# A change to a kernel

A Trainium2 kernel in Tile. Each change is traced through the code before it is run; then its result is given, and at the end why.

## The inputs

From the reference program:

~~~python
D_MODEL = 2048
BATCH = 1
SEQ = 512
DEPTH = 1
N_META = 16
EPS = 1e-6
MLA_HEADS = 16
Q_LORA = 512
KV_LORA = 512
QK_NOPE = 128
QK_ROPE = 64
V_HEAD = 128
ROPE_THETA = 10000.0
Q_BLOCK = 128
SSM_WIDTH = 1024
SSM_GROUP = 16
SSM_GROUPS = SSM_WIDTH // SSM_GROUP
SSM_STATE = 64
DT_MIN = 1e-3
DT_MAX = 1e-1
N_BRANCH = 2
D_FF = -(-8 * D_MODEL // (3 * 256)) * 256
OFF_Q = Q_LORA
OFF_KV = OFF_Q + KV_LORA
OFF_KR = OFF_KV + QK_ROPE
OFF_U = OFF_KR + SSM_WIDTH
IN_WIDTH = OFF_U + N_BRANCH * D_MODEL
kernel_name = "hybrid_mla_s5_gated_block"
~~~

## The kernel

This version passes the check below. Parts that the changes do not touch are left out, as marked.

~~~python
from contextlib import ExitStack
import numpy as np
import concourse.bacc as _bacc
import concourse.bass as bass
import concourse.tile as tile
from concourse import mybir
from concourse.bass_utils import run_bass_kernel_spmd
F32 = mybir.dt.float32
R = mybir.dt.float32r
BF = mybir.dt.bfloat16
I32 = mybir.dt.int32
AF = mybir.ActivationFunctionType
ALU = mybir.AluOpType
AX = mybir.AxisListType
P = 128
D = 2048
KT = 16
META = 16
SEQ = 512
T = META + SEQ
HT = T // 2
HEADS = 16
NFT = 44
NCH = 11
EPS = 1e-6
SCALE = (128 + 64) ** -0.5
NEG = -1.0e30
CL = 8
NC_ = T // CL
BP = 8
BG = 16
def _cols(w):
    k, m = w.shape
    nt, nb = m // P, k // 1024
    a = w.reshape(nb, 8, P, nt, P).transpose(3, 0, 2, 1, 4)
    return a.reshape(nt * nb, P, 1024)
def _prep(i):
    f = lambda n: np.asarray(i[n])
    x = f("x")[0]
    w_in = f("w_in")[0]
    h = np.concatenate([f("meta_tokens"), x], axis=0)
    xT = np.ascontiguousarray(h.T).reshape(KT, P, T)
    wq = f("w_q_up")[0].reshape(512, HEADS, 192)
    wkv = f("w_kv_up")[0].reshape(512, HEADS, 256)
    kt4 = lambda w: w.reshape(4, P, -1).transpose(1, 0, 2).reshape(P, -1)
    kr = w_in[:, 1024:1088]
    x1, x2 = kr[:, :32], kr[:, 32:]
    blocks = [
        _cols(w_in[:, 1088:2112]),
        _cols(w_in[:, 512:1024]),
        _cols(np.concatenate([x1, x2, x2, x1], axis=1)),
        _cols(w_in[:, 0:512]),
        _cols(w_in[:, 2112:6208]),
    ]
    for hd in range(HEADS):
        if hd % 4 == 0:
            a = wq[:, hd:hd + 4, 128:160].reshape(512, P)
            b = wq[:, hd:hd + 4, 160:192].reshape(512, P)
            blocks.append(np.concatenate([kt4(a), kt4(b)], axis=1)[None])
        blocks.append(np.concatenate([kt4(wkv[:, hd, :128]), kt4(wq[:, hd, :128])], axis=1)[None])
        if hd % 2 == 0:
            blocks.append(kt4(wkv[:, hd:hd + 2, 128:].reshape(512, 256))[None])
    blocks.append(_cols(f("w_attn_proj")[0]))
    gl = np.stack([_cols(f("w_glu_val")[0]), _cols(f("w_glu_gate")[0])], axis=1)
    blocks.append(gl.reshape(32, P, 1024))
    blocks.append(_cols(f("w_out")[0]))
    g = _cols(f("w_ffn_gate")[0]).reshape(NFT, 2, P, 1024)
    u = _cols(f("w_ffn_up")[0]).reshape(NFT, 2, P, 1024)
    gu = np.concatenate([g, u], axis=1)
    dn = f("w_ffn_down")[0].reshape(NCH, 4, P, 8, 2, P).transpose(0, 3, 2, 4, 1, 5).reshape(NCH, 8, P, 1024)
# ... lines 71 to 80 left out
    st = lambda v: v.reshape(32, 2, 64).transpose(1, 2, 0).reshape(P, 32)
# ... lines 82 to 85 left out
    def ct(v):
        c = v.transpose(0, 2, 1).reshape(32, 2, 64, 16).transpose(1, 2, 0, 3)
        o = np.zeros((2, 64, 32, 48), v.dtype)
        o[..., :16] = c
        o[0, :, :, 16:32] = c[0]
        o[1, :, :, 32:48] = c[1]
        return o.reshape(P, 32, 48)
# ... lines 93 to 97 left out
    half = 32
# ... lines 99 to 101 left out
    cs = np.stack([np.tile(cos, (4, 1)), np.tile(sin, (4, 1))], axis=1)
    kcs = np.concatenate([cos, cos, -sin, sin], axis=0)
# ... lines 104 to 109 left out
class Stream:
    RAW, HL, AHEAD = 3, 3, 2
    def __init__(self, nc, pool, ap):
        self.nc, self.pool, self.ap, self.n = nc, pool, ap, ap.shape[0]
        self.raw, self.hl = {}, {}
        self.nd = self.ns = self.cur = 0
    def load(self, upto):
        while self.nd < min(upto, self.n):
            b = self.nd
            t = self.pool.tile([P, 1024], F32, tag="wraw", name=f"wraw{b}", bufs=self.RAW)
            self.nc.sync.dma_start(t, self.ap[b])
            self.raw[b] = t
            self.nd += 1
    def split(self, upto):
        while self.ns < min(upto, self.n):
            b = self.ns
            self.load(b + 1)
            w = self.raw.pop(b)
            hi = self.pool.tile([P, 1024], R, tag="whi", name=f"whi{b}", bufs=self.HL)
            lo = self.pool.tile([P, 1024], R, tag="wlo", name=f"wlo{b}", bufs=self.HL)
            self.nc.scalar.activation(hi, w, AF.Copy)
            self.nc.vector.tensor_tensor(lo, w, hi, op=ALU.subtract)
            self.hl[b] = (hi, lo)
            self.ns += 1
    def use(self):
        b = self.cur
        self.cur += 1
        self.split(b + 1 + self.AHEAD)
        self.load(b + 1 + self.AHEAD + self.RAW)
        return self.hl.pop(b)
def build(tc, A, out):
    nc = tc.nc
    ctx = ExitStack()
    with ctx:
        sp = ctx.enter_context(tc.tile_pool(name="sp", bufs=1))
        pp = ctx.enter_context(tc.tile_pool(name="pp", bufs=1, space=bass.MemoryType.PSUM))
        dp = ctx.enter_context(tc.tile_pool(name="dp", bufs=1, space=bass.MemoryType.DRAM))
        ctx.enter_context(tc.manual_schedule())
        _emit(nc, sp, pp, dp, A, out)
def _emit(nc, sp, pp, dp, A, out):
    PE, ACT, DVE, POOL = nc.tensor, nc.scalar, nc.vector, nc.gpsimd
    cnt = [0]
    def sb(shape, dt, tag, bufs=1):
        cnt[0] += 1
        return sp.tile(shape, dt, tag=tag, name=f"{tag}_{cnt[0]}", bufs=bufs)
    BANKS = {"A": 2, "B": 2, "D": 1, "Q": 1, "V": 1}
    def ps(shape, tag):
        cnt[0] += 1
        return pp.tile(shape, F32, tag=tag, name=f"ps{tag}_{cnt[0]}", bufs=BANKS[tag])
    def ev(n=T, dt=F32):
        return sb([P, T], dt, "ev", bufs=3)[:, :n]
    def mm(o, l, r, start, stop):
        PE.matmul(o, lhsT=l, rhs=r, start=start, stop=stop)
    def hilo(hi, lo, src):
        ACT.activation(hi, src, AF.Copy)
        DVE.tensor_tensor(lo, src, hi, op=ALU.subtract)
    def tt(o, a, b, op, eng=DVE):
        eng.tensor_tensor(o, a, b, op=op)
    def stt(o, a, s, b, op0, op1):
        DVE.scalar_tensor_tensor(o, a, s, b, op0=op0, op1=op1)
    def ts(o, a, s1, s2, op0, op1=None):
        if op1 is None:
            DVE.tensor_scalar(o, a, s1, None, op0=op0)
        else:
            DVE.tensor_scalar(o, a, s1, s2, op0=op0, op1=op1)
    MUL, ADD, SUB = ALU.mult, ALU.add, ALU.subtract
    st = Stream(nc, sp, A["wst"])
    ud = dp.tile([1024, CL, NC_], F32, name="ud")
    yd = dp.tile([1024, CL, 64], F32, name="yd")
    kd = dp.tile([16, 64, CL, 16], F32, name="kd")
    sg = dp.tile([32, P, SEQ], F32, name="sg")
    gv = sb([P, 56], F32, "gv")
    nc.sync.dma_start(gv, A["gains"])
    ones = sb([P, P], F32, "ones")
    POOL.memset(ones, 1.0)
    bg_gen = [None]
    def bg(n=1):
        for _ in range(n):
            if bg_gen[0] is None:
                return
            try:
                next(bg_gen[0])
            except StopIteration:
                bg_gen[0] = None
    def dense(X, nk, outs, after=None):
        for b0 in range(0, nk, 8):
            hi, lo = st.use()
            for k in range(8):
                kt = b0 + k
                wh, wl = hi[:, k * P:(k + 1) * P], lo[:, k * P:(k + 1) * P]
                xt = X[kt]
                for o, c0, c1 in outs:
                    mm(o, wh, xt[:, 0, c0:c1], kt == 0, False)
                for o, c0, c1 in outs:
                    mm(o, wh, xt[:, 1, c0:c1], False, False)
                for o, c0, c1 in outs:
                    mm(o, wl, xt[:, 0, c0:c1], False, kt == nk - 1)
            bg()
            if after is not None:
                after()
    def sumsq(acc, src, first, n):
        if first:
            ACT.activation(acc[:, :n], src, AF.Square)
        else:
            q = ev(n)
            ACT.activation(q, src, AF.Square)
            tt(acc[:, :n], acc[:, :n], q, ADD, POOL)
    def rstd_of(acc, n, dim, dst, tags=("Q", "V")):
        cuts = [(0, n)] if n <= 512 else [(0, HT), (HT, T)]
        v = ev(n)
        for (a, b), tg in zip(cuts, tags):
            p = ps([P, 512], tg)
            mm(p[:, :b - a], ones, acc[:, a:b], True, True)
            ts(v[:, a:b], p[:, :b - a], 1.0 / dim, EPS, MUL, ADD)
        y = dst[:, :n]
        ACT.activation(y, v, AF.Abs_reciprocal_sqrt)
        tt(v, v, y, MUL)
        tt(v, v, y, MUL)
        ts(v, v, -0.5, 1.5, MUL, ADD)
        tt(y, y, v, MUL)
# ... lines 230 to 244 left out
    acc = sb([P, T], F32, "acc")
    rstd_x = sb([P, T], F32, "rstd")
    n = []
    for k in range(KT):
# ... lines 249 to 260 left out
        n.append(t)
    def evac_u(j, outs):
        u = ev()
        uv = u.rearrange("p (s c) -> p c s", s=CL)
        for o, c0, c1 in outs:
            r = rstd_x[:, c0:c1].rearrange("p (c s) -> p c s", s=CL)
            tt(uv[:, c0 // CL:c1 // CL], o.rearrange("p (c s) -> p c s", s=CL), r, MUL)
        POOL.dma_start(ud[j * P:(j + 1) * P].rearrange("f s c -> f (s c)"), u)
    def halves(tag0, tag1):
        return [(ps([P, 512], tag0)[:, :HT], 0, HT), (ps([P, 512], tag1)[:, :HT], HT, T)]
# ... lines 271 to 284 left out
    def cmul(o_re, o_im, a_re, a_im, b_re, b_im, t1, t2):
        tt(t1, a_re, b_re, MUL)
        tt(t2, a_im, b_im, MUL)
        tt(o_re, t1, t2, SUB)
        tt(t1, a_re, b_im, MUL)
        tt(t2, a_im, b_re, MUL)
        tt(o_im, t1, t2, ADD)
    MAGIC = 12582912.0
    def ssm():
        prm = sb([P, 3, 32], F32, "sprm")
        POOL.dma_start(prm, A["sprm"])
        lr, li, ls = prm[:, 0], prm[:, 1], prm[:, 2]
        w = sb([P, 16, 32], F32, "sw")
        wi = sb([P, 32], I32, "swi")
        yield
        def exp_(dst, x):
            xc, kf, r, e = w[:, 12], w[:, 13], w[:, 14], w[:, 15]
            ts(xc, x, 88.0, -87.0, ALU.min, ALU.max)
            ts(kf, xc, 1.4426950408889634, MAGIC, MUL, ADD)
            ts(kf, kf, -MAGIC, None, ADD)
            stt(r, kf, -0.693359375, xc, MUL, ADD)
            stt(r, kf, 2.12194440e-4, r, MUL, ADD)
            ts(e, r, 1.0 / 5040, None, MUL)
            for c in (1.0 / 720, 1.0 / 120, 1.0 / 24, 1.0 / 6, 0.5, 1.0):
                stt(e, e, c, r, ADD, MUL)
            ts(e, e, 1.0, None, ADD)
            ts(wi, kf, 127.0, 8388608.0, ADD, MUL)
            tt(e, e, wi.bitcast(F32), MUL)
            stt(dst, x, -87.0, e, ALU.is_ge, MUL)
        step, rr, th = w[:, 0], w[:, 1], w[:, 2:4]
        exp_(step, ls)
        yield
        tt(rr, lr, step, MUL)
        exp_(rr, rr)
        yield
        tt(w[:, 2], li, step, MUL)
        ts(w[:, 3], w[:, 2], 8.0, None, MUL)
        q, a, z = w[:, 4:6], w[:, 6:8], w[:, 8:10]
        sn, co, tA = w[:, 10:12], w[:, 12:14], w[:, 14:16]
        ts(q, th, 0.6366197723675814, MAGIC, MUL, ADD)
        ts(q, q, -MAGIC, None, ADD)
        stt(a, q, -1.5703125, th, MUL, ADD)
        stt(a, q, -4.837512969970703125e-4, a, MUL, ADD)
        stt(a, q, -7.54978995489188216e-8, a, MUL, ADD)
        ts(z, q, 0.25, MAGIC, MUL, ADD)
        ts(z, z, -MAGIC, None, ADD)
        stt(q, z, -4.0, q, MUL, ADD)
        tt(z, a, a, MUL)
        yield
        ts(sn, z, 1.0 / 362880, None, MUL)
        for c in (-1.0 / 5040, 1.0 / 120, -1.0 / 6):
            stt(sn, sn, c, z, ADD, MUL)
        stt(sn, sn, 1.0, a, ADD, MUL)
        ts(co, z, -1.0 / 3628800, None, MUL)
        for c in (1.0 / 40320, -1.0 / 720, 1.0 / 24, -0.5):
            stt(co, co, c, z, ADD, MUL)
        ts(co, co, 1.0, None, ADD)
        stt(tA, q, -1.0, q, MUL, ALU.max)
        ts(z, tA, -1.0, 1.0, MUL, ADD)
        ts(tA, tA, -1.0, 2.0, MUL, ADD)
        tt(q, q, tA, MUL)
        cs_, sn_ = w[:, 6:8], w[:, 2:4]
        yield
        tt(tA, sn, z, MUL)
        tt(sn_, co, q, MUL)
        tt(sn_, sn_, tA, ADD)
# ... lines 351 to 360 left out
        tt(pw[:, 1, :, 1], rr, sn_[:, 0], MUL)
        t1 = w[:, 8:12].rearrange("p a b -> p (a b)")
        t2 = w[:, 12:16].rearrange("p a b -> p (a b)")
        yield
        for m in (1, 2, 4):
            bc = lambda i: pw[:, i, :, m:m + 1].to_broadcast([P, 32, m])
            v1 = t1[:, :32 * m].rearrange("p (a b) -> p a b", b=m)
            v2 = t2[:, :32 * m].rearrange("p (a b) -> p a b", b=m)
            cmul(pw[:, 0, :, m + 1:2 * m + 1], pw[:, 1, :, m + 1:2 * m + 1],
                 pw[:, 0, :, 1:m + 1], pw[:, 1, :, 1:m + 1], bc(0), bc(1), v1, v2)
        tt(e8[:, 2], rr, rr, MUL)
        tt(e8[:, 2], e8[:, 2], e8[:, 2], MUL)
        tt(e8[:, 2], e8[:, 2], e8[:, 2], MUL)
        yield
        cf = sb([P, 2, 32], F32, "scf")
        nr, den, s1 = w[:, 8], w[:, 9], w[:, 10]
        ab_re, ab_im = pw[:, 0, :, 1], pw[:, 1, :, 1]
        ts(nr, ab_re, -1.0, None, ADD)
        tt(den, lr, lr, MUL)
        tt(s1, li, li, MUL)
# ... lines 381 to 387 left out
        tt(s1, nr, li, MUL)
        tt(cf[:, 1], cf[:, 1], s1, SUB)
        tt(cf[:, 1], cf[:, 1], den, MUL)
        yield
        for b in range(4):
            j0, g0 = b * BP, b * BG
            js = slice(j0, j0 + BP)
            Bt = sb([P, 2, BP, 16], F32, "sw")
            POOL.dma_start(Bt, A["sb"][:, :, js])
            Ct = sb([P, 2, BP, 48], F32, "sC")
            POOL.dma_start(Ct, A["sc"][:, :, js])
            Dg = sb([P, BG * 16], F32, "sK")
            POOL.dma_start(Dg, A["sd"][:, g0 * 16:(g0 + BG) * 16])
            U = sb([P, BG, NC_], F32, "U")
            for i in range(CL):
                POOL.dma_start(U[i * 16:(i + 1) * 16],
                               ud[g0 * 16:(g0 + BG) * 16, CL - 1 - i].rearrange("(g p) c -> p g c", p=16))
            yield
            T1 = sb([P, 2 * T], F32, "T1")
            T2 = sb([P, 2 * T], F32, "T2")
            cfb = lambda i: cf[:, i, js].unsqueeze(2).to_broadcast([P, BP, 48])
            c1 = T1[:, :BP * 48].rearrange("p (a b) -> p a b", b=48)
            c2 = T1[:, 512:512 + BP * 48].rearrange("p (a b) -> p a b", b=48)
            c3 = T2[:, :BP * 48].rearrange("p (a b) -> p a b", b=48)
            tt(c1, Ct[:, 0], cfb(0), MUL)
            tt(c2, Ct[:, 1], cfb(1), MUL)
            tt(c1, c1, c2, SUB)
            tt(c2, Ct[:, 0], cfb(1), MUL)
            tt(c3, Ct[:, 1], cfb(0), MUL)
            stt(Ct[:, 1], c2, -1.0, c3, MUL, SUB)
            DVE.tensor_copy(Ct[:, 0], c1)
            yield
            BL = sb([P, 2, BP, CL * 16], F32, "ssA")
            def expand(dst, src, k0, sign):
                pws = lambda i: pw[:, i, js, k0:k0 + CL].unsqueeze(3).to_broadcast([P, BP, CL, 16])
                sv = lambda i: src[:, i, :, 0:16].unsqueeze(2).to_broadcast([P, BP, CL, 16])
                d4 = lambda i: dst[:, i].rearrange("p j (s q) -> p j s q", q=16)
                f4 = lambda t: t[:, :BP * CL * 16].rearrange("p (j s q) -> p j s q", s=CL, q=16)
                a1, a2 = f4(T1), f4(T2)
                op_re, op_im = (SUB, ADD) if sign > 0 else (ADD, SUB)
                tt(a1, sv(0), pws(0), MUL)
                tt(a2, sv(1), pws(1), MUL)
                tt(d4(0), a1, a2, op_re)
                yield
                tt(a1, sv(1), pws(0), MUL)
                tt(a2, sv(0), pws(1), MUL)
                tt(d4(1), a1, a2, op_im)
                yield
            yield from expand(BL, Bt, 0, 1)
            yield
            pk = ps([P, 512], "Q")
            for j in range(BP):
                o = pk[:, j * 32:(j + 1) * 32]
                mm(o, BL[:, 0, j], Ct[:, 0, j, 16:48], True, False)
                mm(o, BL[:, 1, j], Ct[:, 1, j, 16:48], False, True)
            tt(Dg, pk[:, :BG * 16], Dg, ADD)
            for i in range(CL):
                POOL.dma_start(kd[:, g0:g0 + BG, i], Dg[i * 16:(i + 1) * 16].rearrange("p (g o) -> p g o", o=16))
            yield
            BT = sb([P, BP, 2, P], F32, "ssB")
            for j in range(0, BP, 2):
                pt = ps([P, 4, P], "B")
                for i in range(4):
                    PE.transpose(pt[:, i], BL[:, i % 2, j + i // 2], ident)
                ACT.activation(BT[:, j:j + 2].rearrange("p a b c -> p (a b) c"), pt, AF.Copy)
                yield
            ER = sb([P, 4, BP, NC_], F32, "ER")
            er, ei = ER[:, 0], ER[:, 2]
            POOL.memset(er[:, :, 0], 1.0)
            POOL.memset(ei[:, :, 0], 0.0)
            POOL.memset(ER[:, 3, :, 0], 0.0)
            DVE.tensor_copy(er[:, :, 1], e8[:, 0, js])
            DVE.tensor_copy(ei[:, :, 1], e8[:, 1, js])
            DVE.tensor_copy(ER[:, 3, :, 1:], e8[:, 2, js].unsqueeze(2).to_broadcast([P, BP, NC_ - 1]))
            m = 1
            while m + 1 < NC_:
                k = min(m, NC_ - 1 - m)
                v = lambda t: t[:, :BP * k].rearrange("p (a b) -> p a b", b=k)
                bc = lambda t: t[:, :, m:m + 1].to_broadcast([P, BP, k])
                cmul(er[:, :, m + 1:m + 1 + k], ei[:, :, m + 1:m + 1 + k], er[:, :, 1:1 + k], ei[:, :, 1:1 + k],
                     bc(er), bc(ei), v(T1), v(T2))
                m += k
                yield
            ts(ER[:, 1], ER[:, 2], -1.0, None, MUL)
            yield
            E3 = ER.rearrange("p a j c -> p a (j c)")
            V = sb([P, 2, T], F32, "v")
            W = sb([P, 2, T], F32, "w")
            m1 = T1.rearrange("p (a b) -> p a b", a=2)
            m2 = T2.rearrange("p (a b) -> p a b", a=2)
            for h in range(2):
                pS = ps([P, 2, 512], "D")
                for jl in range(4):
                    j = h * 4 + jl
                    for g2 in range(2):
                        for ri in range(2):
                            mm(pS[g2 * 64:(g2 + 1) * 64, ri, jl * NC_:(jl + 1) * NC_],
                               BT[:, j, ri, g2 * 64:(g2 + 1) * 64], U[:, 2 * j + g2], True, True)
                yield
                h0, h1 = h * HT, (h + 1) * HT
                S = pS[:, :, :HT]
                tt(m1[:, :, :HT], S, E3[:, 0:1, h0:h1].to_broadcast([P, 2, HT]), MUL)
                tt(m2[:, :, :HT], S[:, ::-1], E3[:, 2:0:-1, h0:h1], MUL)
                tt(V[:, :, h0:h1], m1[:, :, :HT], m2[:, :, :HT], ADD)
                yield
            for ri in range(2):
                DVE.tensor_tensor_scan(W[:, ri], E3[:, 3], V[:, ri], 0.0, op0=MUL, op1=ADD)
            yield
            tt(m1, W, E3[:, 0:1].to_broadcast([P, 2, T]), MUL)
            tt(m2, W[:, ::-1], E3[:, 1:3], MUL)
            yield
            tt(V, m1, m2, ADD)
            X4 = V.rearrange("p a (j c) -> p a j c", c=NC_)
            TT = sb([P, BG, P], F32, "ssB")
            POOL.memset(TT, 0.0)
            for i in range(CL):
                s = CL - 1 - i
                POOL.dma_start(TT[i * 16:(i + 1) * 16, :, s * 16:],
                               kd[:, g0:g0 + BG, 0:i + 1].rearrange("p g t o -> p g (t o)"))
            yield
            CLt = sb([P, 2, BP, P], F32, "ssA")
            yield from expand(CLt, Ct, 1, -1)
            yield
            Y = sb([P, BG, 64], F32, "T1")
            pys = [ps([P, BP, 64], "V"), ps([P, BP, 64], "Q")]
            for j in range(BP):
                for g2 in range(2):
                    r0, o = g2 * 64, pys[g2][:, j]
                    mm(o, TT[:, 2 * j + g2], U[:, 2 * j + g2, 2:66], True, False)
                    for ri in range(2):
                        mm(o, CLt[r0:r0 + 64, ri, j], X4[r0:r0 + 64, ri, j, 1:65], False, ri == 1)
                if j == 3:
                    yield
            for g2 in range(2):
                ACT.activation(Y[:, g2::2], pys[g2], AF.Copy)
            yield
            for t in range(CL):
                POOL.dma_start(yd[g0 * 16:(g0 + BG) * 16, t].rearrange("(g p) c -> p g c", p=16),
                               Y[t * 16:(t + 1) * 16])
            yield
    kvl = sb([P, 4, T], F32, "ssA")
    acc_kv = sb([P, T], F32, "acc")
    for j in range(4):
        o = halves("A", "B")
        dense(n, KT, o)
        for p, c0, c1 in o:
            tt(kvl[:, j, c0:c1], p, rstd_x[:, c0:c1], MUL)
        sumsq(acc_kv, kvl[:, j], j == 0, T)
    KS = sb([P, 2, T], R, "KS")
    o = halves("A", "B")
    dense(n, KT, o)
    kcs = ev()
    POOL.dma_start(kcs, A["kcs"])
    kr = ev()
    for p, c0, c1 in o:
        tt(kr[:, c0:c1], p, rstd_x[:, c0:c1], MUL)
    tt(kr, kr, kcs, MUL)
    krs = ev()
    POOL.dma_start(krs[0:64], kr[64:128])
    tt(kr[0:64], kr[0:64], krs[0:64], ADD)
    hilo(KS[0:64, 0], KS[0:64, 1], kr[0:64])
    POOL.dma_start(KS[64:128], KS[0:64])
    rs = ev()
    def normed(raw, acc_, nn, gcol, tag0):
        r = ev(nn)
        rstd_of(acc_, nn, 512, r)
        res = []
        for k in range(4):
            t = ev(nn)
            stt(t, raw[k], gv[:, gcol + k:gcol + k + 1], r, MUL, MUL)
            o_ = sb([P, 2, nn], R, f"H{tag0 + k}")
            hilo(o_[:, 0], o_[:, 1], t)
            res.append(o_)
        return res
    kvn = normed([kvl[:, k] for k in range(4)], acc_kv, T, 52, 4)
    q2 = [sb([P, 2, SEQ], F32, t) for t in ("v", "w")]
    ql = [q2[k // 2][:, k % 2] for k in range(4)]
    acc_q = sb([P, T], F32, "acc")
    bg_gen[0] = ssm()
    for j in range(4):
        p = ps([P, 512], "A")
        dense(n, KT, [(p, META, T)])
        tt(ql[j], p, rstd_x[:, META:], MUL)
        sumsq(acc_q, ql[j], j == 0, SEQ)
    qn = None
    for j in range(32):
        p = ps([P, 512], "A")
        dense(n, KT, [(p, META, T)], bg)
        if j == 0:
            qn = normed(ql, acc_q, SEQ, 48, 0)
        e = ev(SEQ)
        tt(e, p, rstd_x[:, META:], MUL)
        ACT.activation(e, e, AF.Sigmoid)
        POOL.dma_start(sg[j], e)
    bg(10 ** 6)
    raw = {}
    for tag, h0, c in (("ssA", 0, 4), ("ssB", 4, 4), ("T1", 8, 2), ("T2", 10, 2), ("v", 12, 2), ("w", 14, 2)):
        t = sb([P, c, SEQ], F32, tag)
        for i in range(c):
            raw[h0 + i] = t[:, i]
    cs = sb([P, 2, SEQ], F32, "sC")
    POOL.dma_start(cs, A["cs"][:, :, META:])
    QS = sb([P, 2, SEQ], R, "U")
    pt01 = sb([P, 2, 4, P], R, "S10")
    pt23a = sb([P, 2, 4, P], R, "S11")
    pt23b = sb([P, 2, 4, P], R, "S12")
    ptm = sb([16, 2, 4, P], R, "S13")
    POOL.memset(pt01[:, :, 0].bitcast(F32), 0.0)
    POOL.memset(pt23b[:, :, 0].bitcast(F32), 0.0)
    PB = [sb([P, 2, T], F32, "S14"), sb([P, 2, T], F32, "S15")]
    qt, kt_, vt, rope4 = {}, {}, {}, {}
    stats = sb([P, 4, 16], F32, "stats")
    def up_rope(grp):
        hi, lo = st.use()
        pab = [ps([P, 512], "A") for _ in range(2)]
        for i in range(2):
            for k in range(4):
                c = (i * 4 + k) * P
                wh, wl = hi[:, c:c + P], lo[:, c:c + P]
                mm(pab[i], wh, qn[k][:, 0], k == 0, False)
                mm(pab[i], wh, qn[k][:, 1], False, False)
                mm(pab[i], wl, qn[k][:, 0], False, k == 3)
        r4 = sb([P, 4, SEQ], R, "ER")
        c_, s_ = cs[:, 0], cs[:, 1]
        a0, b0, a1, b1 = ev(SEQ), ev(SEQ), ev(SEQ), sb([P, SEQ], F32, "acc")
        tt(a0, pab[0], c_, MUL)
        tt(a1, pab[0], s_, MUL)
        tt(b0, pab[1], s_, MUL)
        tt(b1, pab[1], c_, MUL)
        tt(a0, a0, b0, SUB)
        hilo(r4[:, 0], r4[:, 2], a0)
        tt(a1, a1, b1, ADD)
        hilo(r4[:, 1], r4[:, 3], a1)
        rope4[grp] = r4
    def load_qs(h):
        r4, i = rope4[h // 4], h % 4
        for c in range(4):
            POOL.dma_start(QS[c * 32:(c + 1) * 32, h % 2], r4[i * 32:(i + 1) * 32, c])
    wkq = {}
    def up_k(h):
        wkq[h] = st.use()
        hi, lo = wkq[h]
        t = sb([P, 2, T], R, f"S{2 + h % 2}")
        for c0, c1 in ((0, HT), (HT, T)):
            p = ps([P, 512], "A")[:, :HT]
            for k in range(4):
                wh, wl = hi[:, k * P:(k + 1) * P], lo[:, k * P:(k + 1) * P]
                mm(p, wh, kvn[k][:, 0, c0:c1], k == 0, False)
                mm(p, wh, kvn[k][:, 1, c0:c1], False, False)
                mm(p, wl, kvn[k][:, 0, c0:c1], False, k == 3)
            hilo(t[:, 0, c0:c1], t[:, 1, c0:c1], p)
        kt_[h] = t
    def up_q(h):
        hi, lo = wkq.pop(h)
        t = sb([P, 2, SEQ], R, f"S{h % 2}")
        p = ps([P, 512], "A")
        for k in range(4):
            c = (4 + k) * P
            wh, wl = hi[:, c:c + P], lo[:, c:c + P]
            mm(p, wh, qn[k][:, 0], k == 0, False)
            mm(p, wh, qn[k][:, 1], False, False)
            mm(p, wl, qn[k][:, 0], False, k == 3)
        hilo(t[:, 0], t[:, 1], p)
        qt[h] = t
    KB = [(0, META)] + [(META + P * i, META + P * (i + 1)) for i in range(4)]
    def up_v(pr):
        hi, lo = st.use()
        base = 4 + 3 * (pr % 2)
        tm = sb([16, 2, 256], R, f"S{base + 2}")
        ta = [sb([P, 2, 2, 256], R, f"S{base + i}") for i in range(2)]
        vt[pr] = (tm, ta)
        for grp in ((1, 2), (3, 4), (0,)):
            p = ps([P, 2, 256], "A")
            for i, kb in enumerate(grp):
                a, b = KB[kb]
                o = p[:b - a, i]
                for k in range(4):
                    wh, wl = hi[:, k * 256:(k + 1) * 256], lo[:, k * 256:(k + 1) * 256]
                    mm(o, kvn[k][:, 0, a:b], wh, k == 0, False)
                    mm(o, kvn[k][:, 1, a:b], wh, False, False)
                    mm(o, kvn[k][:, 0, a:b], wl, False, k == 3)
            if grp[0]:
                t = ta[grp[0] // 2]
                hilo(t[:, :, 0], t[:, :, 1], p)
            else:
                hilo(tm[:, 0], tm[:, 1], p[:16, 0])
    def scores(h, i):
        kend = META + P * (i + 1)
        q_, k_, qs = qt[h], kt_[h], QS[:, h % 2, i * P:(i + 1) * P]
        qc = slice(i * P, (i + 1) * P)
        if i < 3:
            p = ps([P, 512], "B")
            cuts = [(0, max(kend, 256), p)]
            view = p[:, :kend]
        else:
            p = ps([P, 2, 512], "D")
            cuts = [(0, HT, p[:, 0]), (HT, T, p[:, 1])]
            view = p[:, :, :HT]
        for a, b, o in cuts:
            o_ = o[:, :b - a]
            mm(o_, q_[:, 0, qc], k_[:, 0, a:b], True, False)
            mm(o_, q_[:, 0, qc], k_[:, 1, a:b], False, False)
            mm(o_, q_[:, 1, qc], k_[:, 0, a:b], False, False)
            mm(o_, qs, KS[:, 0, a:b], False, False)
            diag = b >= kend
            mm(o_, qs, KS[:, 1, a:b], False, not diag)
            if diag:
                c = kend - P - a
                mm(o[:, c:c + P], identb, mask, False, True)
        P_ = PB[i // 2][:, i % 2]
        if i < 3:
            Pv = P_[:, :kend]
        else:
            Pv = P_.rearrange("p (a b) -> p a b", a=2)
        s = stats[:, i]
        mx, nb, sm, rc = s[:, 0:1], s[:, 1:2], s[:, 2:3], s[:, 3:4]
        DVE.tensor_reduce(mx, view, axis=AX.X if i < 3 else AX.XY, op=ALU.max)
        ts(nb, mx, -SCALE, None, MUL)
        ACT.activation(Pv, view, AF.Exp, bias=nb, scale=SCALE, accum_out=sm)
        DVE.reciprocal(rc, sm)
        ts(P_[:, :kend], P_[:, :kend], rc, None, MUL)
    def pblk(i, kb):
        a, b = KB[kb]
        return PB[i // 2][:, i % 2, a:b]
    def tr(dst, lst, lo_, hi_, rows=P):
        p = ps([P, 4, P], "Q")
        for pos, i, kb in lst:
            PE.transpose(p[:rows, pos], pblk(i, kb), ident)
        hilo(dst[:rows, 0, lo_:hi_], dst[:rows, 1, lo_:hi_], p[:rows, lo_:hi_])
    pvt = {}
    def pv(h, pair):
        if pair == 0:
            pvt[h] = ps([P, 512], "V")
        o = pvt[h][:, pair * 256:(pair + 1) * 256]
        tm, ta = vt[h // 2]
        c = slice((h % 2) * P, (h % 2) * P + P)
        fl = lambda t, x, a: t[:, x, a:a + 2].rearrange("p a b -> p (a b)")
        items = [(tm[:, 0, c], tm[:, 1, c], fl(ptm, 0, 2 * pair), fl(ptm, 1, 2 * pair))]
        srcs = [(1, pt01, 2), (2, pt01, 0)] if pair == 0 else \
            [(1, pt23a, 0), (2, pt23a, 2), (3, pt23b, 2), (4, pt23b, 0)]
        for kb, t, a in srcs:
            v_ = ta[(kb - 1) // 2]
            items.append((v_[:, (kb - 1) % 2, 0, c], v_[:, (kb - 1) % 2, 1, c], fl(t, 0, a), fl(t, 1, a)))
        for n_, (vh, vl, ph, pl) in enumerate(items):
            mm(o, vh, ph, n_ == 0, False)
            mm(o, vh, pl, False, False)
            mm(o, vl, ph, False, n_ == len(items) - 1)
        if pair == 1:
            ACT.activation(raw[h], pvt.pop(h), AF.Copy)
    for i in range(-1, HEADS + 1):
        c, s, u = i - 1, i, i + 1
        hc, hs, hu = c >= 0, 0 <= s < HEADS, u < HEADS
        if hc:
            tr(pt01, [(1, 1, 2), (2, 0, 1), (3, 1, 1)], 1, 4)
        if hu and u % 4 == 0:
            up_rope(u // 4)
        if hu:
            up_k(u)
            load_qs(u)
        if hc:
            tr(ptm, [(0, 0, 0), (1, 1, 0), (2, 2, 0), (3, 3, 0)], 0, 4, 16)
        if hs:
            scores(s, 0)
            scores(s, 1)
        if hc:
            tr(pt23a, [(0, 2, 1), (1, 3, 1), (2, 2, 2), (3, 3, 2)], 0, 4)
        if hu:
            up_q(u)
        if hc:
            pv(c, 0)
            tr(pt23b, [(1, 3, 4), (2, 2, 3), (3, 3, 3)], 1, 4)
        if hs:
            scores(s, 2)
        if hu and u % 2 == 0:
            up_v(u // 2)
        if hc:
            pv(c, 1)
        if hs:
            scores(s, 3)
    def xtile(tag):
        t = sb([P, 2, SEQ], R, tag)
        return t
    at = []
    for h in range(HEADS):
# ... lines 772 to 774 left out
    def mixg(j):
        t = ev(SEQ)
        POOL.dma_start(t, sg[j])
        return t
    mr = []
    ym = []
    def pair_slot(lst, k):
        k %= 8
        if k >= 6:
            lst.append(sb([P, 2, SEQ], R, f"T{k - 5}"))
        elif k % 2 == 0:
            t = sb([P, 2, 2, SEQ], R, ("ssA", "ssB", "ER")[k // 2])
            lst.extend([t[:, 0], t[:, 1]])
    def load_y(k):
        t = ev(SEQ)
        POOL.dma_start(t, yd[k * P:(k + 1) * P].rearrange("f t c -> f (t c)"))
        g = sb([P, SEQ], F32, "acc")
        ACT.activation(g.rearrange("p (c t) -> p c t", t=CL), t.rearrange("p (t c) -> p c t", t=CL),
                       AF.Gelu_apprx_tanh)
        pair_slot(ym, k)
        hilo(ym[k][:, 0], ym[k][:, 1], g)
    nxt = mixg(0)
    for j in range(KT):
        p = ps([P, 512], "A")
        dense(at, KT, [(p, 0, SEQ)])
        s_ = nxt
# ... lines 801 to 810 left out
        pa, pb = ps([P, 512], "A"), ps([P, 512], "B")
        dense(yl, 8, [(pa, 0, SEQ)])
        dense(yl, 8, [(pb, 0, SEQ)])
        s_ = nxt
        e = sb([P, SEQ], F32, "acc")
# ... lines 816 to 824 left out
    def xres(j):
        t = ev(SEQ)
        POOL.dma_start(t, A["xT"][j][:, META:])
        return t
    acc_h = sb([P, T], F32, "acc")
# ... lines 830 to 832 left out
        p = ps([P, 512], "A")
        dense(mx_, KT, [(p, 0, SEQ)])
        s_ = nxt
# ... lines 836 to 853 left out
        pg = ps([P, 512], "A")
# ... lines 855 to 868 left out
    acc_f = sb([P, T], F32, "acc")
# ... lines 870 to 877 left out
                p = ps([P, 512], "Q" if i == 0 else "V")
# ... lines 879 to 900 left out
_INS = ["xT", "wst", "gains", "sprm", "sb", "sc", "sd", "cs", "kcs", "ident", "identb", "mask"]
def kernel(**inputs):
    arrays = _prep(inputs)
    nc = _bacc.Bacc("TRN2", target_bir_lowering=False, num_devices=1)
    aps = {k: nc.dram_tensor(f"in_{k}", arrays[k].shape, mybir.dt.from_np(arrays[k].dtype), kind="ExternalInput").ap()
           for k in _INS}
    out = nc.dram_tensor("out_0_dram", (KT, P, SEQ), F32, kind="ExternalOutput").ap()
    with tile.TileContext(nc) as tc:
        build(tc, aps, out)
    r = run_bass_kernel_spmd(nc, [{f"in_{k}": arrays[k] for k in _INS}], core_ids=[0])
    o = r.results[0]["out_0_dram"].reshape(D, SEQ)
    return np.ascontiguousarray(o.T).reshape(1, SEQ, D)
~~~

## The check

Each version is built for the chip and then run in the instruction-level simulator with its race detector on. The run must end, and the outputs must be finite and agree with the reference within bounds. A version can fail by a data race, a semaphore race, a deadlock, NaN or inf, wrong values, a read of memory that it has not written, or a refusal by the build. The simulator fills memory that was never written with NaN and refuses most reads of bytes that still belong to an earlier tile. Tile gives a tile its slot at its first write; tiles of one tag take their slots in the order in which the code first writes them, while other ready work may be reordered; a deadlock over slots is found when the kernel is built.

## Change 1, to the kernel above

~~~diff
--- before.py
+++ after.py
@@ -43,6 +43,10 @@
     wq = f("w_q_up")[0].reshape(512, HEADS, 192)
     wkv = f("w_kv_up")[0].reshape(512, HEADS, 256)
     kt4 = lambda w: w.reshape(4, P, -1).transpose(1, 0, 2).reshape(P, -1)
+    def rope(hd):
+        a = wq[:, hd:hd + 4, 128:160].reshape(512, P)
+        b = wq[:, hd:hd + 4, 160:192].reshape(512, P)
+        return np.concatenate([kt4(a), kt4(b)], axis=1)[None]
     kr = w_in[:, 1024:1088]
     x1, x2 = kr[:, :32], kr[:, 32:]
     blocks = [
@@ -53,13 +57,13 @@
         _cols(w_in[:, 2112:6208]),
     ]
     for hd in range(HEADS):
-        if hd % 4 == 0:
-            a = wq[:, hd:hd + 4, 128:160].reshape(512, P)
-            b = wq[:, hd:hd + 4, 160:192].reshape(512, P)
-            blocks.append(np.concatenate([kt4(a), kt4(b)], axis=1)[None])
+        if hd == 0:
+            blocks.append(rope(0))
         blocks.append(np.concatenate([kt4(wkv[:, hd, :128]), kt4(wq[:, hd, :128])], axis=1)[None])
         if hd % 2 == 0:
             blocks.append(kt4(wkv[:, hd:hd + 2, 128:].reshape(512, 256))[None])
+        elif hd % 4 == 3 and hd + 1 < HEADS:
+            blocks.append(rope(hd + 1))
     blocks.append(_cols(f("w_attn_proj")[0]))
     gl = np.stack([_cols(f("w_glu_val")[0]), _cols(f("w_glu_gate")[0])], axis=1)
     blocks.append(gl.reshape(32, P, 1024))
@@ -182,16 +186,20 @@
     nc.sync.dma_start(gv, A["gains"])
     ones = sb([P, P], F32, "ones")
     POOL.memset(ones, 1.0)
-    bg_gen = [None]
-    def bg(n=1):
-        for _ in range(n):
-            if bg_gen[0] is None:
-                return
+    bg_gen, credit, later = [None], [0.0], []
+    def bg(allow=3.3):
+        for item in list(later):
+            item[0] -= 1
+            if item[0] <= 0:
+                later.remove(item)
+                item[1]()
+        credit[0] = min(credit[0] + allow, allow)
+        while bg_gen[0] is not None and credit[0] > 0:
             try:
-                next(bg_gen[0])
+                credit[0] -= next(bg_gen[0])
             except StopIteration:
                 bg_gen[0] = None
-    def dense(X, nk, outs, after=None):
+    def dense(X, nk, outs):
         for b0 in range(0, nk, 8):
             hi, lo = st.use()
             for k in range(8):
@@ -205,8 +213,6 @@
                 for o, c0, c1 in outs:
                     mm(o, wl, xt[:, 0, c0:c1], False, kt == nk - 1)
             bg()
-            if after is not None:
-                after()
     def sumsq(acc, src, first, n):
         if first:
             ACT.activation(acc[:, :n], src, AF.Square)
@@ -296,7 +302,7 @@
         lr, li, ls = prm[:, 0], prm[:, 1], prm[:, 2]
         w = sb([P, 16, 32], F32, "sw")
         wi = sb([P, 32], I32, "swi")
-        yield
+        yield 0.1
         def exp_(dst, x):
             xc, kf, r, e = w[:, 12], w[:, 13], w[:, 14], w[:, 15]
             ts(xc, x, 88.0, -87.0, ALU.min, ALU.max)
@@ -313,10 +319,10 @@
             stt(dst, x, -87.0, e, ALU.is_ge, MUL)
         step, rr, th = w[:, 0], w[:, 1], w[:, 2:4]
         exp_(step, ls)
-        yield
+        yield 6
         tt(rr, lr, step, MUL)
         exp_(rr, rr)
-        yield
+        yield 6
         tt(w[:, 2], li, step, MUL)
         ts(w[:, 3], w[:, 2], 8.0, None, MUL)
         q, a, z = w[:, 4:6], w[:, 6:8], w[:, 8:10]
@@ -330,7 +336,7 @@
         ts(z, z, -MAGIC, None, ADD)
         stt(q, z, -4.0, q, MUL, ADD)
         tt(z, a, a, MUL)
-        yield
+        yield 3
         ts(sn, z, 1.0 / 362880, None, MUL)
         for c in (-1.0 / 5040, 1.0 / 120, -1.0 / 6):
             stt(sn, sn, c, z, ADD, MUL)
@@ -344,7 +350,7 @@
         ts(tA, tA, -1.0, 2.0, MUL, ADD)
         tt(q, q, tA, MUL)
         cs_, sn_ = w[:, 6:8], w[:, 2:4]
-        yield
+        yield 5
         tt(tA, sn, z, MUL)
         tt(sn_, co, q, MUL)
         tt(sn_, sn_, tA, ADD)
@@ -361,7 +367,7 @@
         tt(pw[:, 1, :, 1], rr, sn_[:, 0], MUL)
         t1 = w[:, 8:12].rearrange("p a b -> p (a b)")
         t2 = w[:, 12:16].rearrange("p a b -> p (a b)")
-        yield
+        yield 5
         for m in (1, 2, 4):
             bc = lambda i: pw[:, i, :, m:m + 1].to_broadcast([P, 32, m])
             v1 = t1[:, :32 * m].rearrange("p (a b) -> p a b", b=m)
@@ -371,7 +377,7 @@
         tt(e8[:, 2], rr, rr, MUL)
         tt(e8[:, 2], e8[:, 2], e8[:, 2], MUL)
         tt(e8[:, 2], e8[:, 2], e8[:, 2], MUL)
-        yield
+        yield 5
         cf = sb([P, 2, 32], F32, "scf")
         nr, den, s1 = w[:, 8], w[:, 9], w[:, 10]
         ab_re, ab_im = pw[:, 0, :, 1], pw[:, 1, :, 1]
@@ -388,7 +394,7 @@
         tt(s1, nr, li, MUL)
         tt(cf[:, 1], cf[:, 1], s1, SUB)
         tt(cf[:, 1], cf[:, 1], den, MUL)
-        yield
+        yield 4
         for b in range(4):
             j0, g0 = b * BP, b * BG
             js = slice(j0, j0 + BP)
@@ -402,7 +408,7 @@
             for i in range(CL):
                 POOL.dma_start(U[i * 16:(i + 1) * 16],
                                ud[g0 * 16:(g0 + BG) * 16, CL - 1 - i].rearrange("(g p) c -> p g c", p=16))
-            yield
+            yield 7
             T1 = sb([P, 2 * T], F32, "T1")
             T2 = sb([P, 2 * T], F32, "T2")
             cfb = lambda i: cf[:, i, js].unsqueeze(2).to_broadcast([P, BP, 48])
@@ -416,7 +422,9 @@
             tt(c3, Ct[:, 1], cfb(0), MUL)
             stt(Ct[:, 1], c2, -1.0, c3, MUL, SUB)
             DVE.tensor_copy(Ct[:, 0], c1)
-            yield
+            yield 3.4
+            while left:
+                yield 3.3
             BL = sb([P, 2, BP, CL * 16], F32, "ssA")
             def expand(dst, src, k0, sign):
                 pws = lambda i: pw[:, i, js, k0:k0 + CL].unsqueeze(3).to_broadcast([P, BP, CL, 16])
@@ -428,13 +436,13 @@
                 tt(a1, sv(0), pws(0), MUL)
                 tt(a2, sv(1), pws(1), MUL)
                 tt(d4(0), a1, a2, op_re)
-                yield
+                yield 3.4
                 tt(a1, sv(1), pws(0), MUL)
                 tt(a2, sv(0), pws(1), MUL)
                 tt(d4(1), a1, a2, op_im)
-                yield
+                yield 3.4
             yield from expand(BL, Bt, 0, 1)
-            yield
+            yield 3.4
             pk = ps([P, 512], "Q")
             for j in range(BP):
                 o = pk[:, j * 32:(j + 1) * 32]
@@ -443,14 +451,14 @@
             tt(Dg, pk[:, :BG * 16], Dg, ADD)
             for i in range(CL):
                 POOL.dma_start(kd[:, g0:g0 + BG, i], Dg[i * 16:(i + 1) * 16].rearrange("p (g o) -> p g o", o=16))
-            yield
+            yield 0.4
             BT = sb([P, BP, 2, P], F32, "ssB")
             for j in range(0, BP, 2):
                 pt = ps([P, 4, P], "B")
                 for i in range(4):
                     PE.transpose(pt[:, i], BL[:, i % 2, j + i // 2], ident)
                 ACT.activation(BT[:, j:j + 2].rearrange("p a b c -> p (a b) c"), pt, AF.Copy)
-                yield
+                yield 0.1
             ER = sb([P, 4, BP, NC_], F32, "ER")
             er, ei = ER[:, 0], ER[:, 2]
             POOL.memset(er[:, :, 0], 1.0)
@@ -467,9 +475,9 @@
                 cmul(er[:, :, m + 1:m + 1 + k], ei[:, :, m + 1:m + 1 + k], er[:, :, 1:1 + k], ei[:, :, 1:1 + k],
                      bc(er), bc(ei), v(T1), v(T2))
                 m += k
-                yield
+                yield 0.5 + 0.05 * k
             ts(ER[:, 1], ER[:, 2], -1.0, None, MUL)
-            yield
+            yield 0.5
             E3 = ER.rearrange("p a j c -> p a (j c)")
             V = sb([P, 2, T], F32, "v")
             W = sb([P, 2, T], F32, "w")
@@ -479,23 +487,23 @@
                 pS = ps([P, 2, 512], "D")
                 for jl in range(4):
                     j = h * 4 + jl
-                    for g2 in range(2):
-                        for ri in range(2):
+                    for ri in range(2):
+                        for g2 in range(2):
                             mm(pS[g2 * 64:(g2 + 1) * 64, ri, jl * NC_:(jl + 1) * NC_],
                                BT[:, j, ri, g2 * 64:(g2 + 1) * 64], U[:, 2 * j + g2], True, True)
-                yield
+                yield 3.4
                 h0, h1 = h * HT, (h + 1) * HT
                 S = pS[:, :, :HT]
                 tt(m1[:, :, :HT], S, E3[:, 0:1, h0:h1].to_broadcast([P, 2, HT]), MUL)
                 tt(m2[:, :, :HT], S[:, ::-1], E3[:, 2:0:-1, h0:h1], MUL)
                 tt(V[:, :, h0:h1], m1[:, :, :HT], m2[:, :, :HT], ADD)
-                yield
+                yield 1.9
             for ri in range(2):
                 DVE.tensor_tensor_scan(W[:, ri], E3[:, 3], V[:, ri], 0.0, op0=MUL, op1=ADD)
-            yield
+            yield 1.3
             tt(m1, W, E3[:, 0:1].to_broadcast([P, 2, T]), MUL)
             tt(m2, W[:, ::-1], E3[:, 1:3], MUL)
-            yield
+            yield 2.4
             tt(V, m1, m2, ADD)
             X4 = V.rearrange("p a (j c) -> p a j c", c=NC_)
             TT = sb([P, BG, P], F32, "ssB")
@@ -504,27 +512,30 @@
                 s = CL - 1 - i
                 POOL.dma_start(TT[i * 16:(i + 1) * 16, :, s * 16:],
                                kd[:, g0:g0 + BG, 0:i + 1].rearrange("p g t o -> p g (t o)"))
-            yield
+            yield 1.3
             CLt = sb([P, 2, BP, P], F32, "ssA")
             yield from expand(CLt, Ct, 1, -1)
-            yield
+            yield 3.4
             Y = sb([P, BG, 64], F32, "T1")
             pys = [ps([P, BP, 64], "V"), ps([P, BP, 64], "Q")]
             for j in range(BP):
                 for g2 in range(2):
-                    r0, o = g2 * 64, pys[g2][:, j]
-                    mm(o, TT[:, 2 * j + g2], U[:, 2 * j + g2, 2:66], True, False)
-                    for ri in range(2):
-                        mm(o, CLt[r0:r0 + 64, ri, j], X4[r0:r0 + 64, ri, j, 1:65], False, ri == 1)
+                    mm(pys[g2][:, j], TT[:, 2 * j + g2], U[:, 2 * j + g2, 2:66], True, False)
+                for ri in range(2):
+                    for g2 in range(2):
+                        r = slice(g2 * 64, g2 * 64 + 64)
+                        mm(pys[g2][:, j], CLt[r, ri, j], X4[r, ri, j, 1:65], False, ri == 1)
                 if j == 3:
-                    yield
+                    yield 0.1
             for g2 in range(2):
                 ACT.activation(Y[:, g2::2], pys[g2], AF.Copy)
-            yield
+            yield 3.4
             for t in range(CL):
                 POOL.dma_start(yd[g0 * 16:(g0 + BG) * 16, t].rearrange("(g p) c -> p g c", p=16),
                                Y[t * 16:(t + 1) * 16])
-            yield
+            yield 0.1
+    left = {"kv"}
+    bg_gen[0] = ssm()
     kvl = sb([P, 4, T], F32, "ssA")
     acc_kv = sb([P, T], F32, "acc")
     for j in range(4):
@@ -534,52 +545,58 @@
             tt(kvl[:, j, c0:c1], p, rstd_x[:, c0:c1], MUL)
         sumsq(acc_kv, kvl[:, j], j == 0, T)
     KS = sb([P, 2, T], R, "KS")
+    kcs = sb([P, T], F32, "T2")
+    POOL.dma_start(kcs, A["kcs"])
     o = halves("A", "B")
     dense(n, KT, o)
-    kcs = ev()
-    POOL.dma_start(kcs, A["kcs"])
-    kr = ev()
+    kr = sb([P, T], F32, "U")
     for p, c0, c1 in o:
         tt(kr[:, c0:c1], p, rstd_x[:, c0:c1], MUL)
     tt(kr, kr, kcs, MUL)
-    krs = ev()
-    POOL.dma_start(krs[0:64], kr[64:128])
-    tt(kr[0:64], kr[0:64], krs[0:64], ADD)
-    hilo(KS[0:64, 0], KS[0:64, 1], kr[0:64])
-    POOL.dma_start(KS[64:128], KS[0:64])
-    rs = ev()
-    def normed(raw, acc_, nn, gcol, tag0):
-        r = ev(nn)
+    krs = sb([64, T], F32, "T1")
+    POOL.dma_start(krs, kr[64:128])
+    def krope():
+        tt(kr[0:64], kr[0:64], krs, ADD)
+        hilo(KS[0:64, 0], KS[0:64, 1], kr[0:64])
+        POOL.dma_start(KS[64:128], KS[0:64])
+    later.append([2, krope])
+    left.discard("kv")
+    def normed(raw, acc_, nn, gcol, tag0, per):
+        r = sb([P, T], F32, "acc")[:, :nn]
         rstd_of(acc_, nn, 512, r)
-        res = []
-        for k in range(4):
+        res = [None] * 4
+        def piece(k):
             t = ev(nn)
             stt(t, raw[k], gv[:, gcol + k:gcol + k + 1], r, MUL, MUL)
-            o_ = sb([P, 2, nn], R, f"H{tag0 + k}")
-            hilo(o_[:, 0], o_[:, 1], t)
-            res.append(o_)
+            res[k] = sb([P, 2, nn], R, f"H{tag0 + k}")
+            hilo(res[k][:, 0], res[k][:, 1], t)
+            left.discard((tag0, k))
+        for k in range(4):
+            left.add((tag0, k))
+            later.append([1 + k // per, lambda k=k: piece(k)])
         return res
-    kvn = normed([kvl[:, k] for k in range(4)], acc_kv, T, 52, 4)
+    kvn = normed([kvl[:, k] for k in range(4)], acc_kv, T, 52, 4, 2)
     q2 = [sb([P, 2, SEQ], F32, t) for t in ("v", "w")]
     ql = [q2[k // 2][:, k % 2] for k in range(4)]
-    acc_q = sb([P, T], F32, "acc")
-    bg_gen[0] = ssm()
+    acc_q = None
     for j in range(4):
         p = ps([P, 512], "A")
         dense(n, KT, [(p, META, T)])
         tt(ql[j], p, rstd_x[:, META:], MUL)
+        if j == 0:
+            acc_q = sb([P, T], F32, "acc")
         sumsq(acc_q, ql[j], j == 0, SEQ)
     qn = None
     for j in range(32):
         p = ps([P, 512], "A")
-        dense(n, KT, [(p, META, T)], bg)
+        dense(n, KT, [(p, META, T)])
         if j == 0:
-            qn = normed(ql, acc_q, SEQ, 48, 0)
+            qn = normed(ql, acc_q, SEQ, 48, 0, 1)
         e = ev(SEQ)
         tt(e, p, rstd_x[:, META:], MUL)
         ACT.activation(e, e, AF.Sigmoid)
         POOL.dma_start(sg[j], e)
-    bg(10 ** 6)
+    bg(1e9)
     raw = {}
     for tag, h0, c in (("ssA", 0, 4), ("ssB", 4, 4), ("T1", 8, 2), ("T2", 10, 2), ("v", 12, 2), ("w", 14, 2)):
         t = sb([P, c, SEQ], F32, tag)
@@ -597,50 +614,52 @@
     PB = [sb([P, 2, T], F32, "S14"), sb([P, 2, T], F32, "S15")]
     qt, kt_, vt, rope4 = {}, {}, {}, {}
     stats = sb([P, 4, 16], F32, "stats")
+    ring = [0]
+    def up_ps(shape=(P, 512)):
+        ring[0] += 1
+        return ps(list(shape), ("A", "A", "Q")[ring[0] % 3])
+    rope_rest = []
     def up_rope(grp):
         hi, lo = st.use()
-        pab = [ps([P, 512], "A") for _ in range(2)]
+        r4 = sb([P, 4, SEQ], R, "ER")
+        rope4[grp] = r4
+        part = [ev(SEQ), ev(SEQ), ev(SEQ), sb([P, SEQ], F32, "acc")]
+        c_, s_ = cs[:, 0], cs[:, 1]
         for i in range(2):
+            p = up_ps()
             for k in range(4):
                 c = (i * 4 + k) * P
                 wh, wl = hi[:, c:c + P], lo[:, c:c + P]
-                mm(pab[i], wh, qn[k][:, 0], k == 0, False)
-                mm(pab[i], wh, qn[k][:, 1], False, False)
-                mm(pab[i], wl, qn[k][:, 0], False, k == 3)
-        r4 = sb([P, 4, SEQ], R, "ER")
-        c_, s_ = cs[:, 0], cs[:, 1]
-        a0, b0, a1, b1 = ev(SEQ), ev(SEQ), ev(SEQ), sb([P, SEQ], F32, "acc")
-        tt(a0, pab[0], c_, MUL)
-        tt(a1, pab[0], s_, MUL)
-        tt(b0, pab[1], s_, MUL)
-        tt(b1, pab[1], c_, MUL)
-        tt(a0, a0, b0, SUB)
-        hilo(r4[:, 0], r4[:, 2], a0)
-        tt(a1, a1, b1, ADD)
-        hilo(r4[:, 1], r4[:, 3], a1)
-        rope4[grp] = r4
+                mm(p, wh, qn[k][:, 0], k == 0, False)
+                mm(p, wh, qn[k][:, 1], False, False)
+                mm(p, wl, qn[k][:, 0], False, k == 3)
+            tt(part[i], p, (c_, s_)[i], MUL)
+            tt(part[2 + i], p, (s_, c_)[i], MUL)
+        rope_rest.append(lambda: (tt(part[0], part[0], part[1], SUB), hilo(r4[:, 0], r4[:, 2], part[0])))
+        rope_rest.append(lambda: (tt(part[2], part[2], part[3], ADD), hilo(r4[:, 1], r4[:, 3], part[2])))
     def load_qs(h):
         r4, i = rope4[h // 4], h % 4
         for c in range(4):
             POOL.dma_start(QS[c * 32:(c + 1) * 32, h % 2], r4[i * 32:(i + 1) * 32, c])
     wkq = {}
-    def up_k(h):
-        wkq[h] = st.use()
+    def up_k(h, half):
+        if half == 0:
+            wkq[h] = st.use()
+            kt_[h] = sb([P, 2, T], R, f"S{2 + h % 2}")
         hi, lo = wkq[h]
-        t = sb([P, 2, T], R, f"S{2 + h % 2}")
-        for c0, c1 in ((0, HT), (HT, T)):
-            p = ps([P, 512], "A")[:, :HT]
-            for k in range(4):
-                wh, wl = hi[:, k * P:(k + 1) * P], lo[:, k * P:(k + 1) * P]
-                mm(p, wh, kvn[k][:, 0, c0:c1], k == 0, False)
-                mm(p, wh, kvn[k][:, 1, c0:c1], False, False)
-                mm(p, wl, kvn[k][:, 0, c0:c1], False, k == 3)
-            hilo(t[:, 0, c0:c1], t[:, 1, c0:c1], p)
-        kt_[h] = t
+        t = kt_[h]
+        c0, c1 = half * HT, (half + 1) * HT
+        p = up_ps()[:, :HT]
+        for k in range(4):
+            wh, wl = hi[:, k * P:(k + 1) * P], lo[:, k * P:(k + 1) * P]
+            mm(p, wh, kvn[k][:, 0, c0:c1], k == 0, False)
+            mm(p, wh, kvn[k][:, 1, c0:c1], False, False)
+            mm(p, wl, kvn[k][:, 0, c0:c1], False, k == 3)
+        hilo(t[:, 0, c0:c1], t[:, 1, c0:c1], p)
     def up_q(h):
         hi, lo = wkq.pop(h)
         t = sb([P, 2, SEQ], R, f"S{h % 2}")
-        p = ps([P, 512], "A")
+        p = up_ps()
         for k in range(4):
             c = (4 + k) * P
             wh, wl = hi[:, c:c + P], lo[:, c:c + P]
@@ -657,7 +676,7 @@
         ta = [sb([P, 2, 2, 256], R, f"S{base + i}") for i in range(2)]
         vt[pr] = (tm, ta)
         for grp in ((1, 2), (3, 4), (0,)):
-            p = ps([P, 2, 256], "A")
+            p = up_ps((P, 2, 256))
             for i, kb in enumerate(grp):
                 a, b = KB[kb]
                 o = p[:b - a, i]
@@ -704,13 +723,20 @@
         DVE.tensor_reduce(mx, view, axis=AX.X if i < 3 else AX.XY, op=ALU.max)
         ts(nb, mx, -SCALE, None, MUL)
         ACT.activation(Pv, view, AF.Exp, bias=nb, scale=SCALE, accum_out=sm)
-        DVE.reciprocal(rc, sm)
-        ts(P_[:, :kend], P_[:, :kend], rc, None, MUL)
+        norm_prev()
+        def norm():
+            DVE.reciprocal(rc, sm)
+            ts(P_[:, :kend], P_[:, :kend], rc, None, MUL)
+        norms.append(norm)
+    norms = []
+    def norm_prev():
+        while norms:
+            norms.pop()()
     def pblk(i, kb):
         a, b = KB[kb]
         return PB[i // 2][:, i % 2, a:b]
     def tr(dst, lst, lo_, hi_, rows=P):
-        p = ps([P, 4, P], "Q")
+        p = up_ps((P, 4, P))
         for pos, i, kb in lst:
             PE.transpose(p[:rows, pos], pblk(i, kb), ident)
         hilo(dst[:rows, 0, lo_:hi_], dst[:rows, 1, lo_:hi_], p[:rows, lo_:hi_])
@@ -737,33 +763,45 @@
     for i in range(-1, HEADS + 1):
         c, s, u = i - 1, i, i + 1
         hc, hs, hu = c >= 0, 0 <= s < HEADS, u < HEADS
+        norm_prev()
         if hc:
             tr(pt01, [(1, 1, 2), (2, 0, 1), (3, 1, 1)], 1, 4)
-        if hu and u % 4 == 0:
-            up_rope(u // 4)
+        if i < 0:
+            up_rope(0)
         if hu:
-            up_k(u)
-            load_qs(u)
+            up_k(u, 0)
+        if rope_rest:
+            rope_rest.pop(0)()
         if hc:
             tr(ptm, [(0, 0, 0), (1, 1, 0), (2, 2, 0), (3, 3, 0)], 0, 4, 16)
+        if rope_rest:
+            rope_rest.pop(0)()
+        if hu:
+            load_qs(u)
+        if hu:
+            up_k(u, 1)
+        if hc:
+            tr(pt23a, [(0, 2, 1), (1, 3, 1), (2, 2, 2), (3, 3, 2)], 0, 4)
         if hs:
             scores(s, 0)
+        if hc:
+            tr(pt23b, [(1, 3, 4), (2, 2, 3), (3, 3, 3)], 1, 4)
+        if hs:
             scores(s, 1)
         if hc:
-            tr(pt23a, [(0, 2, 1), (1, 3, 1), (2, 2, 2), (3, 3, 2)], 0, 4)
+            pv(c, 0)
+        if hs:
+            scores(s, 2)
         if hu:
             up_q(u)
+        if hs:
+            scores(s, 3)
         if hc:
-            pv(c, 0)
-            tr(pt23b, [(1, 3, 4), (2, 2, 3), (3, 3, 3)], 1, 4)
-        if hs:
-            scores(s, 2)
+            pv(c, 1)
         if hu and u % 2 == 0:
             up_v(u // 2)
-        if hc:
-            pv(c, 1)
-        if hs:
-            scores(s, 3)
+        elif hu and u % 4 == 3 and u + 1 < HEADS:
+            up_rope((u + 1) // 4)
     def xtile(tag):
         t = sb([P, 2, SEQ], R, tag)
         return t
~~~

### Trace

**Step 1. The diff in order.**
- `_prep`: the rope blocks for groups 1 to 3 move behind the K block of heads 3, 7, 11.
- `bg`: it now runs a `later` list, then spends `credit` (3.3 a call, capped) against the costs `ssm` yields. `dense` loses `after`.
- `ssm`: costs on yields; `while left` before `BL` (tag `ssA`); two matmul loops interchanged.
- `bg_gen[0] = ssm()` moves ahead of `kvl`. `kcs`, `kr`, `krs` take tags `T2`, `U`, `T1`. `krope` and the pieces of `normed` are deferred; `r` takes tag `acc`.
- Attention: `up_ps` rotates A, A, Q; `up_rope` and `up_k` are split; the reciprocal scaling is deferred in `norms`; the head loop is reordered.

**Step 2. Stream order.** Uses: i=-1 takes rope(0), k(0), v(0). u=3 takes k(3), then `up_rope(1)`; u=4 takes k(4), v(2). Blocks: rope(0), k0, v0, k1, k2, v, k3, rope(4), k4, v. u=15 has `u + 1 < HEADS` false, and so has `_prep`. The orders agree.

**Step 3. The credit, run by hand.** Each `dense` over KT=16 calls `bg` twice. Earlier calls leave credit at 3.3, and the cap makes call 1 start at 3.3. Costs in order: 0.1, 6, 6, 3, 5, 5, 5, 4, 7, 3.4. Calls 1 to 8 are the `kvl` loop, 9 and 10 the rope key.
- c1: 3.3, 3.2, -2.8. c2: 0.5, -5.5. c3: -2.2. c4: 1.1, -1.9. c5: 1.4, -3.6. c6: -0.3. c7: 3.0, -2.0. c8: 1.3, -3.7. c9: -0.4. c10: 2.9, pays 4, -1.1.

The generator has not reached block b=0 when `kr` (`U`), `kcs` (`T2`) and `krs` (`T1`) are written. `kvl` in `ssA` is guarded by `while left`.

**Step 4. Is `kr` finished before ssm takes tag `U`?** `later.append([2, krope])` makes krope due at the second call, c12. At c11 its count goes from 2 to 1, and pieces 0 and 1 of `kvn` run. Then credit is 2.2 and the step costing 7 is traced: `U = sb([P, BG, NC_], F32, "U")` with eight `POOL.dma_start(U[...])`. Tag `U` has one slot, and `tt(kr[0:64], kr[0:64], krs, ADD)` plus the `hilo` from `kr` come only at c12. So the new tile's first write stands in the code before the old tile's last reads. Those reads are on DVE and ACT, and the waiting write is on the Pool queue. `krs` was loaded by an earlier Pool DMA. If engines run ahead of each other this resolves; if the traced order is also the order of slot allocation, it is stuck here.

**Step 5. `T1` and `T2`.** c12: -1.5, krope and pieces 2, 3 done, `left` empty. c13: 1.8, the `T1`/`T2` section runs after krope. `kcs` was read before c11. These two tags close. `ssA`: c14 passes `while left` only after all `kvl` reads. It closes too.

**Step 6. Are `ql` tiles (tags `v`, `w`) finished before ssm's V and W?** `q2` puts ql[0], ql[1] in `v`, and ql[2], ql[3] in `w`. Calls 11 to 18 are the q loop, 19 and 20 the first gate `dense`. After c20, `normed(ql, acc_q, SEQ, 48, 0, 1)` queues counts 1, 2, 3, 4: pieces at c21, c22, c23, c24.

The generator meanwhile:
- c13: 1.8, pays 3.4, -1.6. c14: 1.7, first expand half, -1.7. c15: 1.6, -1.8. c16: 1.5, -1.9.
- c17: 1.4; pays 0.4, four times 0.1, 0.55 (k=1), 0.6 (k=2): -0.55.
- c18: 2.75; k=4, 8, 16 cost 0.7, 0.9, 1.3: -0.15.
- c19: 3.15; k=32 costs 2.1, k=1 costs 0.55, then 0.5: about 0.
- The pS matmuls (3.4) fall at c19 or c20 by rounding. Either way c20 ends at -0.1.
- c21: 3.2; the next step is `tt(V[:, :, h0:h1], ...)` for h=0.

So at c21 the order is piece 0 (reads ql[0]), then the first write of `V` in the single slot of tag `v`. Piece 1, `stt(t, raw[k], ...)` with raw[1] = `q2[0][:, 1]`, is traced at c22.

**Step 7. Does anything close it?** `left` then holds (0,1), (0,2), (0,3), but it is tested only before `BL` of each b, and b=0 passed that test at c14. The write of `V` is a DVE `tensor_tensor`; the read that must release the slot is a DVE `scalar_tensor_tensor` behind it. The Trainium skill's PSUM page states that the VectorE queue is strict FIFO, so on the traced order the write waits for an instruction that cannot start before it. That is a cycle within one engine, on every timing.

**Step 8. Tag `w`.** c21 ends at -2.1 after V h=0 (1.9) and the h=1 matmuls (3.4). c22: 1.2, V h=1, -0.7. c23: 2.6, `tensor_tensor_scan(W[:, ri], ...)` first writes `W`, while piece 3, reading ql[3] in `w`, comes at c24. The same inversion occurs again.

**Step 9. `r` in tag `acc`.** The first write of `r` is the `Abs_reciprocal_sqrt`, after both matmuls that read `acc_kv`. Its last read is piece 3 at c12. `acc_q` is created after the first q `dense` (c11, c12), so its first write follows. For the second `normed` the readers end at c24, and `acc` is next written in attention. This tag closes.

**Step 10. The interchanged matmuls.** pS: each has start and stop both true, so nothing accumulates. pys: per j, the g2=0 and g2=1 groups lie in banks V and Q, and the 64-row halves go to different banks. A later j's start clears bits only over finished groups. No fault appears.

**Step 11. Attention.** `norm_prev()` after each Exp scales the previous block, and the loop head scales block 3 before `tr(pt01...)`. `scores(s,0)` and `scores(s,1)` overwrite PB[0] after pt01 and ptm; PB[1] is overwritten by `scores(s,2)` after pt23b. Both rope_rest pops come before `load_qs(u)`, and the old `r4` was last read by `load_qs` of u%4==3. The three `ev` tiles and `acc` of `up_rope` have no other claimant between. `up_ps` over A, A, Q holds each bank only until its evacuation. No inversion here.

**Step 12. Weighing.** The left-out lines hold no generator step: every yield appears in the diff. Two places put a single-slot tile's first write ahead of the earlier tile's last reads across queues or on one queue: `U` at c11, and `v` (then `w`) on DVE itself at c21 and c23. The body runs under `tc.manual_schedule()`, whose name points to keeping the written order; only free reordering by the builder would let piece 1 pass the blocked write. The forecast is a slot deadlock found when the kernel is built.

Verdict before the run: it deadlocks (chance of passing: 12 in 100).

### Result

The version deadlocked.

~~~text
DeadlockException: Deadlock detected!
Tile wraw42_2407 (needed by I-2408, InstDMACopy from kernel.py::124) is waiting for a slot of tag 'wraw' of pool 'sp' (bufs=3); all of that tag's slots are held by wraw39_2245, wraw40_2288, wraw41_2352.
Tile v_135_2314 (needed by I-2385, InstTensorTensor from kernel.py::171) is waiting for a slot of tag 'v' of pool 'sp' (bufs=1); all of that tag's slots are held by v_102_1836.
If the tiles on a line above must be live at the same time, raise bufs= for their tag or give some of them another tag.
  line 946, in kernel: with tile.TileContext(nc) as tc:
~~~

## Trying a fix

Steps 6 and 7 found it: `v_135_2314` is ssm's `V`, blocked at I-2385, and `v_102_1836` is `q2[0]`, still unread by piece 1. `wraw42_2407` is secondary: splits queue behind I-2385. A guard covering all `ql` reads also closes step 8's tag `w`.

~~~diff
--- before.py
+++ after.py
@@ -424,5 +424,5 @@
             DVE.tensor_copy(Ct[:, 0], c1)
             yield 3.4
-            while left:
+            while left - {"q"}:
                 yield 3.3
             BL = sb([P, 2, BP, CL * 16], F32, "ssA")
@@ -480,4 +480,6 @@
             yield 0.5
             E3 = ER.rearrange("p a j c -> p a (j c)")
+            while left:
+                yield 3.3
             V = sb([P, 2, T], F32, "v")
             W = sb([P, 2, T], F32, "w")
@@ -578,4 +580,5 @@
     kvn = normed([kvl[:, k] for k in range(4)], acc_kv, T, 52, 4, 2)
     q2 = [sb([P, 2, SEQ], F32, t) for t in ("v", "w")]
+    left.add("q")
     ql = [q2[k // 2][:, k % 2] for k in range(4)]
     acc_q = None
@@ -593,4 +596,5 @@
         if j == 0:
             qn = normed(ql, acc_q, SEQ, 48, 0, 1)
+            left.discard("q")
         e = ev(SEQ)
         tt(e, p, rstd_x[:, META:], MUL)
~~~

`q` stays in `left` until the four q pieces are queued, so `V` and `W` are first written after piece 3 at c24. The `BL` guard ignores `q` and keeps its timing. No tile or bank is added, and `left` is empty long before `bg(1e9)`, so that drain ends. `U` at c11 waits across queues without a cycle. The remaining risk is a fault in attention or in left-out lines that this deadlock hid. Chance of passing: 84 in 100.

The patched version passed the check.

The message and the passing run bear out that the order of `v` against the q pieces was the fault, and the run shows that `U` at c11 needs no guard in this check; the patched version was not run on a chip. The patch cures the fault. It gives up an overlap: the pS matmuls, `V` and `W` of b=0 wait until c24 at the earliest. The marking of `"q"` in `left`, its exclusion from the `BL` guard and the new guard before `V` were tested only together.

## Why change 1 failed

The rule is Tile's slot rule: a tile's first write waits for the last use of the tile that holds its slot. Here the write and the releasing read share the DVE queue, so under the manual schedule the traced order decides. Before the change `normed` emitted all four pieces at once, after 12 steps of ssm, and `V` was first written at step 28. That distance alone protected the slots.

On a chip. The build stops while the instructions are being ordered, so no program exists and nothing reaches a chip.

The trace in hindsight. The forecast was right. Steps 6 and 7 decided it: the call-by-call credit puts the write of `V` ahead of piece 1, and a recount gives the same credits.

Step 12 is too wide in ranking `U` at c11 beside `v` as a place for the deadlock. The message lists no `U`, and the patched version passed with that order unchanged: the waiting write is on the Pool queue, the releasing reads are on DVE and ACT, and nothing they need stands behind that write. Step 4 had left this open.

The `w` inversion of step 8 is not shown by the message, since it comes later; the guard before `V` covers it as well. No step foresaw the `wraw` line, which is a consequence.

To carry over. When reads of a single-slot tile are deferred while a generator runs on a cost budget, count calls to find whether the generator's first write of that tag is traced before the last deferred read. If it is, ask whether that read, or anything it needs, stands behind the write in the write's queue. On one engine under the manual schedule it does; across engines it may not, and then the write only waits. Where it does, a guard before the write closes the cycle; if the generator reaches the guard before the deferred reads are registered, it does so only if it also holds then.
